# PSUM bank sharing in the tail: output projection, FFN products and down projection, with the final residual steps moved

A Trainium2 kernel in Tile, reviewed for correctness before it was run.

## The reference

~~~python
import math
import jax, jax.numpy as jnp
from jax import lax
import numpy as np
D_MODEL = 1024
BATCH = 1
SEQ = 1024
DEPTH = 1
GRID_W = 64
CTX_LEN = 256
D_HYENA = 512
HYENA_ORDER = 2
FILTER_EMB = 33
FILTER_WIDTH = 64
FILTER_TARGET = 1e-2
FAST_DECAY_PCT = 0.3
SLOW_DECAY_PCT = 1.5
N_HEADS = 4
HEAD_DIM = 64
D_ATTN = N_HEADS * 2 * HEAD_DIM
ROPE_BASE = 10000.0
Q_BLOCK = 128
D_FF = ((8 * D_MODEL + 3 * 256 - 1) // (3 * 256)) * 256
EPS = 1e-6
OFF_Q = (HYENA_ORDER + 1) * D_HYENA
OFF_K = OFF_Q + D_ATTN
OFF_V = OFF_K + D_ATTN
OFF_G = OFF_V + D_ATTN
N_COLS = OFF_G + 2 * D_MODEL
kernel_name = 'hybrid_hyena_diffattn_dit_block'
def rmsnorm(x, g):
    xf = x.astype(jnp.float32)
    y = xf * lax.rsqrt(jnp.mean(xf * xf, axis=-1, keepdims=True) + EPS)
    return (y * g.astype(jnp.float32)).astype(x.dtype)
def modulate(h, shift, scale):
    return h * (1.0 + scale) + shift
def short_conv(u, w, b):
    L = u.shape[1]
    up = jnp.pad(u, ((0, 0), (1, 1), (0, 0)))
    return up[:, :L] * w[0] + up[:, 1:L + 1] * w[1] + up[:, 2:] * w[2] + b
def hyena_filters(L, fw1, fb1, fw2, fb2, fw3, fb3, ffreq):
    f32 = jnp.float32
    bands = (FILTER_EMB - 1) // 2
    t = jnp.linspace(0.0, 1.0, L, dtype=f32)[:, None]
    w = (2.0 * math.pi / L) * jnp.arange(L, dtype=f32)[:, None]
    fr = jnp.linspace(1e-4, bands - 1, bands, dtype=f32)[None, :]
    z = jnp.concatenate([t, jnp.cos(fr * w), -jnp.sin(fr * w)], axis=-1)
    freq = ffreq.astype(f32)
    hdn = jnp.sin(freq * (z @ fw1.astype(f32) + fb1.astype(f32)))
    hdn = jnp.sin(freq * (hdn @ fw2.astype(f32) + fb2.astype(f32)))
    h = (hdn @ fw3.astype(f32) + fb3.astype(f32)).reshape(L, HYENA_ORDER, 2, D_HYENA)
    deltas = jnp.abs(jnp.linspace(math.log(FILTER_TARGET) / SLOW_DECAY_PCT,
                                  math.log(FILTER_TARGET) / FAST_DECAY_PCT, D_HYENA, dtype=f32))
    h = h * jnp.exp(-t * deltas)[:, None, None, :]
    h_fwd, h_bwd = h[:, :, 0], h[:, :, 1]
    circ = jnp.concatenate([h_fwd, jnp.zeros((1, HYENA_ORDER, D_HYENA), f32), h_bwd[:0:-1]], axis=0)
    return jnp.fft.rfft(circ, axis=0)
def fftconv(u, hk, dbias):
    L = u.shape[1]
    uf = u.astype(jnp.float32)
    y = jnp.fft.irfft(jnp.fft.rfft(uf, n=2 * L, axis=1) * hk[None], n=2 * L, axis=1)[:, :L]
    return (y + uf * dbias.astype(jnp.float32)).astype(u.dtype)
def hyena_branch(u, conv_w, conv_b, fw1, fb1, fw2, fb2, fw3, fb3, ffreq, dbias):
    L = u.shape[1]
    u = short_conv(u, conv_w, conv_b)
    parts = jnp.split(u, HYENA_ORDER + 1, axis=-1)
    hk = hyena_filters(L, fw1, fb1, fw2, fb2, fw3, fb3, ffreq)
    z = parts[0]
    for n in range(HYENA_ORDER):
        z = parts[n + 1] * fftconv(z, hk[:, n], dbias[n])
    return z
def _rotate(x, pos):
    half = x.shape[-1] // 2
    inv = ROPE_BASE ** (-jnp.arange(half, dtype=jnp.float32) / half)
    ang = pos.astype(jnp.float32)[:, None] * inv[None, :]
    cos = jnp.cos(ang)[None, :, None, None, :].astype(x.dtype)
    sin = jnp.sin(ang)[None, :, None, None, :].astype(x.dtype)
    x1, x2 = x[..., :half], x[..., half:]
    return jnp.concatenate([x1 * cos - x2 * sin, x1 * sin + x2 * cos], axis=-1)
def rope_2d(x, row, col):
    h = x.shape[-1] // 2
    return jnp.concatenate([_rotate(x[..., :h], row), _rotate(x[..., h:], col)], axis=-1)
def diff_attention(q, k, v, lam):
    B, H, _, Lq, d = q.shape
    nb = Lq // Q_BLOCK
    qb = jnp.moveaxis(q.reshape(B, H, 2, nb, Q_BLOCK, d), 3, 0)
    scale = HEAD_DIM ** -0.5
    def block(qi):
        s = jnp.einsum('bhiqd,bhikd->bhiqk', qi, k).astype(jnp.float32) * scale
        p = jax.nn.softmax(s, axis=-1)
        a = (p[:, :, 0] - lam * p[:, :, 1]).astype(v.dtype)
        return jnp.einsum('bhqk,bhkv->bhqv', a, v)
    o = lax.map(block, qb)
    return jnp.moveaxis(o, 0, 2).reshape(B, H, Lq, 2 * d)
def heads_out(o, subln_g, lam_init):
    B, H, L, dv = o.shape
    o = rmsnorm(o, subln_g) * (1.0 - lam_init)
    return o.transpose(0, 2, 1, 3).reshape(B, L, H * dv)
def swiglu(h, w_gate, w_up, w_down):
    return (jax.nn.silu(h @ w_gate) * (h @ w_up)) @ w_down
def setup_inputs(seed: int = 0) -> dict:
    key = jax.random.key(seed)
    ks = jax.random.split(key, 40)
    f32 = jnp.float32
    def nrm(i, shape, s):
        return jax.random.normal(ks[i], shape, f32) * s
    return {
        'x': nrm(0, (BATCH, SEQ, D_MODEL), 1.0),
        'c': nrm(1, (BATCH, D_MODEL), 1.0),
        'ctx': nrm(2, (BATCH, CTX_LEN, D_MODEL), 1.0),
        'c_ctx': nrm(3, (D_MODEL,), 1.0),
        'w_ada': nrm(4, (DEPTH, D_MODEL, 6 * D_MODEL), 0.5 * D_MODEL ** -0.5),
        'b_ada': nrm(5, (DEPTH, 6 * D_MODEL), 0.01),
        'g_mix_pre': 1.0 + nrm(6, (DEPTH, D_MODEL), 0.05),
        'g_mix_post': 1.0 + nrm(7, (DEPTH, D_MODEL), 0.05),
        'g_ffn_pre': 1.0 + nrm(8, (DEPTH, D_MODEL), 0.05),
        'g_ffn_post': 1.0 + nrm(9, (DEPTH, D_MODEL), 0.05),
        'w_in': nrm(10, (DEPTH, D_MODEL, N_COLS), D_MODEL ** -0.5),
        'hy_conv_w': nrm(11, (DEPTH, 3, (HYENA_ORDER + 1) * D_HYENA), 0.5),
        'hy_conv_b': nrm(12, (DEPTH, (HYENA_ORDER + 1) * D_HYENA), 0.01),
        'hy_f_w1': nrm(13, (DEPTH, FILTER_EMB, FILTER_WIDTH), FILTER_EMB ** -0.5),
        'hy_f_b1': nrm(14, (DEPTH, FILTER_WIDTH), 0.1),
        'hy_f_w2': nrm(15, (DEPTH, FILTER_WIDTH, FILTER_WIDTH), FILTER_WIDTH ** -0.5),
        'hy_f_b2': nrm(16, (DEPTH, FILTER_WIDTH), 0.1),
        'hy_f_w3': nrm(17, (DEPTH, FILTER_WIDTH, HYENA_ORDER * 2 * D_HYENA), 0.03 * FILTER_WIDTH ** -0.5),
        'hy_f_b3': nrm(18, (DEPTH, HYENA_ORDER * 2 * D_HYENA), 0.003),
        'hy_f_freq': 1.0 + nrm(19, (DEPTH, FILTER_WIDTH), 0.05),
        'hy_bias': nrm(20, (DEPTH, HYENA_ORDER, D_HYENA), 1.0),
        'lambda_q1': nrm(21, (DEPTH, HEAD_DIM), 0.1),
        'lambda_k1': nrm(22, (DEPTH, HEAD_DIM), 0.1),
        'lambda_q2': nrm(23, (DEPTH, HEAD_DIM), 0.1),
        'lambda_k2': nrm(24, (DEPTH, HEAD_DIM), 0.1),
        'att_subln_g': 1.0 + nrm(25, (DEPTH, 2 * HEAD_DIM), 0.05),
        'w_hy_up': nrm(26, (DEPTH, D_HYENA, D_MODEL), D_HYENA ** -0.5),
        'w_att_up': nrm(27, (DEPTH, D_ATTN, D_MODEL), D_ATTN ** -0.5),
        'w_out': nrm(28, (DEPTH, D_MODEL, D_MODEL), D_MODEL ** -0.5),
        'w_ffn_gate': nrm(29, (DEPTH, D_MODEL, D_FF), D_MODEL ** -0.5),
        'w_ffn_up': nrm(30, (DEPTH, D_MODEL, D_FF), D_MODEL ** -0.5),
        'w_ffn_down': nrm(31, (DEPTH, D_FF, D_MODEL), D_FF ** -0.5),
    }
def reference(x, c, ctx, c_ctx, w_ada, b_ada, g_mix_pre, g_mix_post, g_ffn_pre, g_ffn_post,
              w_in, hy_conv_w, hy_conv_b, hy_f_w1, hy_f_b1, hy_f_w2, hy_f_b2, hy_f_w3, hy_f_b3,
              hy_f_freq, hy_bias, lambda_q1, lambda_k1, lambda_q2, lambda_k2, att_subln_g,
              w_hy_up, w_att_up, w_out, w_ffn_gate, w_ffn_up, w_ffn_down):
    B, L, D = x.shape
    C = ctx.shape[1]
    rows = L // GRID_W
    row = jnp.repeat(jnp.arange(rows, dtype=jnp.int32), GRID_W)
    col = jnp.tile(jnp.arange(GRID_W, dtype=jnp.int32), rows)
    f32 = jnp.float32
    for layer in range(DEPTH):
        last = layer == DEPTH - 1
        hy_p = (hy_conv_w[layer], hy_conv_b[layer], hy_f_w1[layer], hy_f_b1[layer], hy_f_w2[layer],
                hy_f_b2[layer], hy_f_w3[layer], hy_f_b3[layer], hy_f_freq[layer], hy_bias[layer])
        ada = jax.nn.silu(c) @ w_ada[layer] + b_ada[layer]
        sh1, sc1, g1, sh2, sc2, g2 = jnp.split(ada[:, None, :], 6, axis=-1)
        ada_c = jax.nn.silu(c_ctx) @ w_ada[layer] + b_ada[layer]
        csh1, csc1, cg1, csh2, csc2, cg2 = jnp.split(ada_c, 6, axis=-1)
        lam_init = 0.8 - 0.6 * math.exp(-0.3 * layer)
        lam = (jnp.exp(jnp.sum(lambda_q1[layer].astype(f32) * lambda_k1[layer].astype(f32)))
               - jnp.exp(jnp.sum(lambda_q2[layer].astype(f32) * lambda_k2[layer].astype(f32))) + lam_init)
        hc = modulate(rmsnorm(ctx, g_mix_pre[layer]), csh1, csc1)
        if last:
            kv_c = hc @ w_in[layer][:, OFF_K:OFF_G]
        else:
            proj_c = hc @ w_in[layer]
            kv_c = proj_c[..., OFF_K:OFF_G]
        k_c = kv_c[..., :D_ATTN].reshape(B, C, N_HEADS, 2, HEAD_DIM)
        v_c = kv_c[..., D_ATTN:].reshape(B, C, N_HEADS, 2 * HEAD_DIM)
        h = modulate(rmsnorm(x, g_mix_pre[layer]), sh1, sc1)
        proj = h @ w_in[layer]
        y_hy = hyena_branch(proj[..., :OFF_Q], *hy_p) @ w_hy_up[layer]
        q = rope_2d(proj[..., OFF_Q:OFF_K].reshape(B, L, N_HEADS, 2, HEAD_DIM), row, col)
        k = rope_2d(proj[..., OFF_K:OFF_V].reshape(B, L, N_HEADS, 2, HEAD_DIM), row, col)
        v = proj[..., OFF_V:OFF_G].reshape(B, L, N_HEADS, 2 * HEAD_DIM)
        k_all = jnp.concatenate([k, k_c], axis=1).transpose(0, 2, 3, 1, 4)
        v_all = jnp.concatenate([v, v_c], axis=1).transpose(0, 2, 1, 3)
        o = diff_attention(q.transpose(0, 2, 3, 1, 4), k_all, v_all, lam)
        y_att = heads_out(o, att_subln_g[layer], lam_init) @ w_att_up[layer]
        g_hy, g_att = jnp.split(jax.nn.sigmoid(proj[..., OFF_G:]), 2, axis=-1)
        mixed = (g_hy * y_hy + g_att * y_att) @ w_out[layer]
        x = x + g1 * rmsnorm(mixed, g_mix_post[layer])
        hf = modulate(rmsnorm(x, g_ffn_pre[layer]), sh2, sc2)
        f = swiglu(hf, w_ffn_gate[layer], w_ffn_up[layer], w_ffn_down[layer])
        x = x + g2 * rmsnorm(f, g_ffn_post[layer])
        if not last:
            qc = proj_c[..., OFF_Q:OFF_K].reshape(B, C, N_HEADS, 2, HEAD_DIM).transpose(0, 2, 3, 1, 4)
            oc = diff_attention(qc, k_c.transpose(0, 2, 3, 1, 4), v_c.transpose(0, 2, 1, 3), lam)
            yc_att = heads_out(oc, att_subln_g[layer], lam_init) @ w_att_up[layer]
            yc_hy = hyena_branch(proj_c[..., :OFF_Q], *hy_p) @ w_hy_up[layer]
            gc_hy, gc_att = jnp.split(jax.nn.sigmoid(proj_c[..., OFF_G:]), 2, axis=-1)
            mixed_c = (gc_hy * yc_hy + gc_att * yc_att) @ w_out[layer]
            ctx = ctx + cg1 * rmsnorm(mixed_c, g_mix_post[layer])
            hfc = modulate(rmsnorm(ctx, g_ffn_pre[layer]), csh2, csc2)
            fc = swiglu(hfc, w_ffn_gate[layer], w_ffn_up[layer], w_ffn_down[layer])
            ctx = ctx + cg2 * rmsnorm(fc, g_ffn_post[layer])
    return x
_drawn_inputs = setup_inputs
def setup_inputs(seed=0):
    import zlib
    import numpy as np
    out = dict(_drawn_inputs(seed))
    spreads = {}
    factors = {'b_ada': 3.126,
     'g_mix_pre': 3.073,
     'g_mix_post': 3.656,
     'g_ffn_pre': 3.005,
     'g_ffn_post': 3.797,
     'hy_conv_b': 8.0,
     'hy_f_freq': 8.0,
     'lambda_q1': 8.0,
     'lambda_k1': 8.0,
     'lambda_q2': 5.571,
     'lambda_k2': 3.468,
     'att_subln_g': 27.782}
    for name, (base, spread) in spreads.items():
        noise = np.random.default_rng([zlib.crc32(name.encode()), seed]).standard_normal(out[name].shape)
        drawn = base * np.exp(spread * noise) if base else spread * noise
        out[name] = __import__('jax').numpy.asarray(drawn.astype(out[name].dtype))
    for name, factor in factors.items():
        out[name] = (out[name] * factor).astype(out[name].dtype)
    return out
~~~

## The kernel before

This version deadlocked:

~~~text
DeadlockException: Deadlock detected!
Tile om_9438 (needed by I-9439, InstTensorCopy from kernel.py::926) is waiting for a slot of tag 'om' (without tag= or offset=, a tile's tag is its name) of pool 'out' (bufs=8); all of that tag's slots are held by om_8791, om_8830, om_8869, om_8908, om_8947, om_8986, om_9025, om_9064.
Tile bc_9396 (needed by I-9397, InstMatmult from kernel.py::147) is waiting for a slot of tag 'acc' of pool 'pacc2' (bufs=6); all of that tag's slots are held by ps_9086, ps_9146, ps_9232, ps_9269, ps_9306, ps_9368.
Tile whi_9540 (needed by I-9542, InstTensorCopy from kernel.py::950) is waiting for a slot of tag 'whi' (without tag= or offset=, a tile's tag is its name) of pool 'wring' (bufs=2); all of that tag's slots are held by whi_9455, whi_9494.
Tile wraw_9605 (needed by I-9606, InstDMACopy from kernel.py::99) is waiting for a slot of tag 'wraw' (without tag= or offset=, a tile's tag is its name) of pool 'wring' (bufs=2); all of that tag's slots are held by wraw_9536, wraw_9538.
If the tiles on a line above must be live at the same time, raise bufs= for their tag or give some of them another tag.
  line 1284, in kernel: with tile.TileContext(nc) as tc:
~~~

Parts that the change does not touch are left out, as marked.

~~~python
import math
import numpy as np
import concourse.bass as bass
import concourse.tile as tile
from concourse import mybir
from concourse.masks import make_identity
F32 = mybir.dt.float32
F32R = mybir.dt.float32r
I32 = mybir.dt.int32
AF = mybir.ActivationFunctionType
ALU = mybir.AluOpType
AX = mybir.AxisListType
PSUM = bass.MemoryType.PSUM
DRAM = bass.MemoryType.DRAM
P = 128
L, D, C, DFF = 1024, 1024, 256, 2816
KD = D // P
NMIN = 40
NF = DFF // P
NH = 4
NG1 = 8
ORDER = 'MFAX04SBabstpGHw15qx26ry37zUV'
NQUAD, NPAIR, NGEN = 4, 4, 8
NP = 5
NWA = 5
NWB = 1
NA1, NA2, OMA = 16, 1, 1
NHK, NUT = 3, 2
NKB = 3
NS, NTR = 3, 2
NHY = 6
FILL3 = ((10, 0), (1, 11), (2, 12), (3, 4, 5))
NGT = 16
NAB = 2
NGB = 12
UPO = (0, 0, 1, 1)
AP1 = 0
FCUT = (1, 0, 0, 0)
# ... lines 39 to 42 left out
NHS = 12
NC11 = 3
LA = 1
SQB = 3
EPS = 1e-6
SQ = math.sqrt(0.5)
MAGIC = 12582912.0
# ... lines 50 to 52 left out
LAM_INIT = 0.8 - 0.6
V_BADA, V_GMPRE, V_GMPOST, V_GFPRE, V_GFPOST = 0, 48, 56, 64, 72
V_CW, V_CB, V_DB, V_SUB = 80, 116, 128, 136
NV = 137
def block_kernel(tc, xT, ctxT, cvec, cT, wada1, wada, vecs, lamv, dbias, zT, fw1, fw2, fv, fw3, decay, mfs, mis, rope,
                 win, wup, wout, wgate, wupf, wdown, outT):
    nc = tc.nc
    V, A, G, T = nc.vector, nc.scalar, nc.gpsimd, nc.tensor
    HSE = V
    LO = [V]
    CE = ((V,), (V,), (V,), (V,), (V,))
    SE = (V,)
    QE = (V,)
    M2ENG = V
    RENG, RLENG = V, G
# ... lines 68 to 82 left out
    def pool(name, bufs=1, side=None, **k):
        return tc.tile_pool(name=name, bufs=bufs, side=side, **k)
# ... lines 85 to 87 left out
    ident = cp.tile([P, P], F32, name="ident")
    make_identity(nc, ident)
    ones = cp.tile([P, P], F32, name="ones")
    G.memset(ones, 1.0)
    vec = cp.tile([P, NV], F32, name="vec")
    nc.sync.dma_start(out=vec, in_=vecs)
    cols = cp.tile([P, 64], F32, name="cols")
    lamc = cp.tile([P, 4], F32, name="lamc")
    mcol = cp.tile([P, 48], F32, name="mcol")
    def wload_raw(src, nk=8):
        raw = wp.tile([P, nk * P], F32, tag="wraw", bufs=2, name="wraw")
# ... lines 99 to 102 left out
    def wsplit(raw, nk=8, neng=None):
        hi = wp.tile([P, nk * P], F32R, tag="whi", bufs=2, name="whi")
        lo = wp.tile([P, nk * P], F32R, tag="wlo", bufs=2, name="wlo")
# ... lines 106 to 117 left out
    def ada_tile(dstcol, sbc, j, tag_pool, nb=NWA):
        w = tag_pool.tile([P, D], F32, tag="wada", bufs=nb, name="wada_t")
# ... lines 120 to 130 left out
    def rstd_dg(pt, acc, n, dim, sp, tag, bufs, dtag="dg"):
        nb = n // P
        ss = pt.tile([P, 512], F32, tag=tag, bufs=bufs, name="ss")
        for b in range(nb):
            T.matmul(out=ss[:, b:b + 1], lhsT=acc[:, b * P:(b + 1) * P], rhs=ones[:, 0:1], start=True, stop=True)
        r = sp.tile([P, 4], F32, tag="rs", bufs=2, name="rs")
        m = sp.tile([P, 4], F32, tag="rs_m", bufs=2, name="rs_m")
        q = sp.tile([P, 4], F32, tag="rs_q", bufs=2, name="rs_q")
        ts(m[:, :nb], ss[:, :nb], 1.0 / dim, EPS, ALU.mult, ALU.add)
        rsqrt_tail(r[:, :nb], m[:, :nb], q[:, :nb])
        dg = sp.tile([P, n], F32, tag=dtag, bufs=1, name="dg")
# ... lines 142 to 144 left out
    def diag_bc(pt, dg, n, tag, bufs):
        bc = pt.tile([P, 512], F32, tag=tag, bufs=bufs, name="bc")
        T.matmul(out=bc[:, :n], lhsT=ones, rhs=dg, start=True, stop=True)
        return bc
    def rstd_bc(pt, acc, n, dim, sp, tag, bufs):
        return diag_bc(pt, rstd_dg(pt, acc, n, dim, sp, tag, bufs), n, tag, bufs)
    hstack = contextlib.ExitStack()
    hp = hstack.enter_context(pool("h", side="left"))
    h_hi = [None] * KD
    h_lo = [None] * KD
    kspec = [[dp.tile([P, 8, 512], F32, name=f"kspec{o}{c}") for c in range(2)] for o in range(2)]
    praw = [dp.tile([P, L], F32, name=f"praw{i}") for i in range(12)]
    graw = [dp.tile([P, L], F32, name=f"graw{i}") for i in range(16)]
    zs = [[dp.tile([P, L], F32R, name=f"zs{j}{i}") for i in range(4)] for j in range(2)]
    qs = [[dp.tile([P, L], F32R, name=f"qs{j}{i}") for i in range(4)] for j in range(2)]
    ks = [[dp.tile([P, L + C], F32R, name=f"ks{j}{i}") for i in range(4)] for j in range(2)]
    vs = [[dp.tile([P, 10, P], F32R, name=f"vs{j}{i}") for i in range(4)] for j in range(2)]
    ys = [dp.tile([P, L], F32, name=f"ys{i}") for i in range(4)]
    yn = [[dp.tile([P, L], F32R, name=f"yn{j}{i}") for i in range(3)] for j in range(2)]
    gstk = contextlib.ExitStack()
    gpl = gstk.enter_context(pool("gt", side="left"))
    pacc = gstk.enter_context(pool("pacc", bufs=2, side="right", space=PSUM))
    fstack = contextlib.ExitStack()
    fp = fstack.enter_context(pool("fft", side="right"))
    pf = fstack.enter_context(pool("pf", bufs=6, side="left", space=PSUM))
    def quad(name="quad"):
        return fp.tile([P, 4, 512], F32, tag="quad", bufs=NQUAD, name=name)
    def pair(name="pair"):
        return fp.tile([P, 2, 512], F32, tag="pair", bufs=NPAIR, name=name)
    def psf(name="psf"):
        return pf.tile([P, 512], F32, tag="f", bufs=6, name=name)
    RE, IM = slice(0, 256), slice(256, 512)
    SLOT = {0: 0, 2: 1, 1: 2, 3: 3}
# ... lines 178 to 199 left out
    def sd_from_psum(p0, p1, S, D, slot):
        xb = fp.tile([P, 512], F32, tag="xb", bufs=2, name="xb")
        A.copy(out=xb, in_=p1)
        tt(S[:, slot], p0, xb, ALU.add)
        tt(D[:, slot], p0, xb, ALU.subtract)
    def gscale(dst, gcol, sccol):
        ts(dst, sccol, 1.0, gcol, ALU.add, ALU.mult)
    fstk = contextlib.ExitStack()
    fl = fstk.enter_context(pool("filt", side="right"))
    mf = fp.tile([P, 8, 2, P], F32, name="mf")
    mfn = fl.tile([P, 8, P], F32, name="mfn")
    hd_hi = fl.tile([65, L], F32R, name="hd_hi")
    hd_lo = fl.tile([65, L], F32R, name="hd_lo")
    fvt = fl.tile([P, 4], F32, name="fvt")
    w1 = fl.tile([33, 64], F32, name="w1")
    w2 = fl.tile([P, 64], F32, name="w2")
    zt = fp.tile([P, L], F32, tag="pair", bufs=NPAIR, name="zt")[0:33, :]
# ... lines 217 to 221 left out
    hdf = fp.tile([P, L], F32, tag="pair", bufs=NPAIR, name="hdf")[0:65, :]
    hd1 = fp.tile([P, L], F32, tag="pair", bufs=NPAIR, name="hd1")[:, 0:512]
    G.memset(hdf[64:65, :], 1.0)
    csil = cp.tile([P, KD, 2], F32, name="csil")
    nc.sync.dma_start(out=csil, in_=cT)
    act(csil, csil, AF.Silu)
    def ada_rows(hh):
        ap2 = [pacc.tile([P, 512], F32, tag="acc", name="ada_ps") for z in range(2)]
        for q in range(KD):
            w = hp.tile([P, D], F32, tag="hh", bufs=8, name="w_ada")
# ... lines 232 to 236 left out
    def ada_cols(hh, ap2):
        arow = fp.tile([P, L], F32, tag="pair", bufs=NPAIR, name="arow")[0:2, :]
        for z in range(2):
            A.copy(out=arow[:, z * 512:(z + 1) * 512], in_=ap2[z][0:2, :])
        apt = psf("apt")
        for z in range(8):
# ... lines 243 to 252 left out
    def sin_arg(ps, bcol):
        ys_ = fp.tile([P, 4, 512], F32, tag="quad", bufs=NQUAD, name="sy")
# ... lines 255 to 271 left out
    for n in range(2):
        act(hdf[0:64, n * 512:(n + 1) * 512], y[n * 64:(n + 1) * 64, :], AF.Sin)
    A.copy(out=hd_hi, in_=hdf)
    tt(hd_lo, hdf, f(hd_hi), ALU.subtract)
    xk = []
    def load_x(ks):
        for k in ks:
            xk.append(hp.tile([P, L], F32, tag="hx", bufs=8, name="xk"))
# ... lines 280 to 287 left out
    def load_mf():
        matrices(mf, mfs, lambda: wp.tile([P, 1024], F32, tag="wraw", bufs=2, name="mraw"))
        act(mfn, mf[:, :, 1], AF.Copy, scale=-1.0)
    def mfm(part, r):
        return mfn[:, r] if part == 2 else mf[:, r, part]
    fg = fstk.enter_context(pool("fgen", side="right"))
    def filter_spec(o, c):
        fr = fp.tile([P, 512], F32, tag="xb", bufs=2, name="fr")[0:65, :]
# ... lines 296 to 298 left out
        fh = fg.tile([65, 512], F32R, tag="fh", bufs=1, name="fh")
        fo = fg.tile([65, 512], F32R, tag="fo", bufs=1, name="fo")
        A.copy(out=fh, in_=fr)
        tt(fo, fr, f(fh), ALU.subtract)
        dbt = fg.tile([1, 256], F32, tag="dbt", bufs=1, name="dbt")
        nc.scalar.dma_start(out=dbt, in_=dbias[o:o + 1, c * 256:(c + 1) * 256])
        gen = [None] * 8
        def make(r):
            dec = fg.tile([P, 256], F32, tag="dec", bufs=6, name="dec")
# ... lines 308 to 312 left out
            x = fg.tile([P, 512], F32, tag="gx", bufs=NGEN, name="gx")
# ... lines 314 to 336 left out
    def x_stats():
        acc = fp.tile([P, L], F32, tag="quad", bufs=NQUAD, name="acc")
        act(acc, xk[0], AF.Square)
        for k in range(1, KD):
            sq = fp.tile([P, L], F32, tag="pair", bufs=NPAIR, name="sq")
            act(sq, xk[k], AF.Square)
            tt(acc, acc, sq, ALU.add)
        ss = psf()
        for b in range(8):
            T.matmul(out=ss[:, b:b + 1], lhsT=acc[:, b * P:(b + 1) * P], rhs=ones[:, 0:1], start=True, stop=True)
        rq = cp.tile([P, 24], F32, name="rq")
        ts(rq[:, 0:8], ss[:, 0:8], 1.0 / D, EPS, ALU.mult, ALU.add)
        rsqrt_tail(rq[:, 8:16], rq[:, 0:8], rq[:, 16:24])
        for n in range(2):
            dg = gpl.tile([P, 512], F32, tag="gt", bufs=2, name="dg")
            for b in range(4):
                ts(dg[:, b * P:(b + 1) * P], ident, rq[:, 8 + n * 4 + b:9 + n * 4 + b], None, ALU.mult, ALU.bypass)
            bc = psf("bc")
            T.matmul(out=bc, lhsT=ones, rhs=dg, start=True, stop=True)
            bcs.append(bc)
    def x_scale(k):
        for n in range(2):
            sl = slice(n * 512, (n + 1) * 512)
            tt(xk[k][:, sl], xk[k][:, sl], bcs[n], ALU.mult)
    def modulate(k):
        x = fp.tile([P, L], F32, tag="pair", bufs=NPAIR, name="ht")
        act(x, xk[k], AF.Identity, bias=cols[:, k:k + 1], scale=mcol[:, k:k + 1])
        h_hi[k] = hp.tile([P, L], F32R, tag="hh", bufs=8, name="h_hi")
        A.copy(out=h_hi[k], in_=x)
        h_lo[k] = hp.tile([P, L], F32R, tag="hx", bufs=8, name="h_lo")
        tt(h_lo[k], x, f(h_hi[k]), ALU.subtract)
# ... lines 368 to 375 left out
    SD = {}
    def filter_mid(i):
        make, sd = cur[i]
        S, D_ = SD[i] = quad(), quad()
# ... lines 380 to 385 left out
    def filter_mid2(i):
        make, sd = cur[i]
        S, D_ = SD[i]
        sd(1, S, D_)
        sd(3, S, D_)
    def filter_end(i):
        o, c = todo[i]
        S, D_ = SD[i]
        X = quad()
        dft8_even(S, -1, X)
        nc.sync.dma_start(out=kspec[o][c][:, 0:4], in_=X)
        X = quad()
        dft8_odd(D_, -1, X)
        nc.sync.dma_start(out=kspec[o][c][:, 4:8], in_=X)
    def raw_tile(m, dst, ps_tile=None, gt_tile=None):
        whi, wlo = wload(win[m])
        for n in range(2):
            ps = ps_tile() if ps_tile else pacc.tile([P, 512], F32, tag="acc", name="ps")
            proj(ps, whi, wlo, hx[n])
            gt = gt_tile() if gt_tile else gpl.tile([P, 512], F32, tag="gt", bufs=2, name="gt")
            A.copy(out=gt, in_=ps)
            nc.sync.dma_start(out=dst[:, n * 512:(n + 1) * 512], in_=gt)
    start = dict(
        A=lambda: ada_ps.update({0: ada_rows(0)}), B=lambda: ada_ps.update({1: ada_rows(1)}),
        a=lambda: ada_cols(0, ada_ps[0]), b=lambda: ada_cols(1, ada_ps[1]),
        X=lambda: load_x(range(KD)), M=load_mf, S=x_stats,
        s=lambda: [x_scale(k) for k in range(4)], t=lambda: [x_scale(k) for k in range(4, KD)],
        G=lambda: [modulate(k) for k in range(4)], H=lambda: [modulate(k) for k in range(4, KD)],
        U=lambda: raw_tile(0, praw[0]), V=lambda: raw_tile(1, praw[1]),
# ... lines 415 to 421 left out
    hy = contextlib.ExitStack()
    yp = hy.enter_context(pool("hy", side="right"))
    def hyena_conv(m, dst):
        raw = yp.tile([P, L + 2], F32, tag="cv", bufs=1, name="cv")
# ... lines 426 to 433 left out
    mi = yp.tile([P, 8, 2, P], F32, name="mi")
    matrices(mi, mis, lambda: yp.tile([P, 1024], F32, tag="hk", bufs=NHK, name="mraw"))
    def fftconv(u, o, c, p, filler):
        by_r = lambda t: t.rearrange("p h (a r) -> p h r a", r=8)
        S, D_ = quad(), quad()
        for r in (0, 2, 1, 3):
            pt = psf()
            for j, rr in enumerate((r, r + 4)):
                for h in range(2):
                    T.transpose(out=pt[:, j * 256 + h * P:j * 256 + (h + 1) * P], in_=by_r(u)[:, h, rr], identity=ident)
            ut = yp.tile([P, 512], F32, tag="ut", bufs=NUT, name="ut")
            A.copy(out=ut, in_=pt)
            pp = []
            for j in range(2):
# ... lines 448 to 455 left out
        def times_k(X, half):
            for b in range(2):
                kk = yp.tile([P, 2, 512], F32, tag="hk", bufs=NHK, name="kk")
# ... lines 459 to 474 left out
        S, D_ = quad(), quad()
# ... lines 476 to 479 left out
        def finish(r, Hs):
# ... lines 481 to 485 left out
            yt = fp.tile([P, 512], F32, tag="xb", bufs=2, name="yt")
            A.copy(out=yt, in_=ps)
            pq = psf()
            for h in range(2):
# ... lines 490 to 494 left out
        H = quad()
# ... lines 496 to 499 left out
        H = quad()
# ... lines 501 to 504 left out
    def hyena_out(c, z):
        for h in range(2):
            hi = yp.tile([P, L], F32R, tag="hk", bufs=NHK, name="zhi")
            lo = yp.tile([P, L], F32R, tag="hk", bufs=NHK, name="zlo")
            A.copy(out=hi, in_=z[:, h])
            tt(lo, z[:, h], f(hi), ALU.subtract)
            rawdma(zs[0][c * 2 + h], hi)
            rawdma(zs[1][c * 2 + h], lo)
    def part(o, c):
        p = yp.tile([P, 2, L], F32, tag="u", bufs=3, name="u")
# ... lines 515 to 540 left out
    at = contextlib.ExitStack()
    ap = at.enter_context(pool("att", side="right"))
    pa = at.enter_context(pool("pa", bufs=1, side="left", space=PSUM))
    pcs = contextlib.ExitStack()
    pc = [pcs.enter_context(pool("pc", bufs=4 - NTR, side="left", space=PSUM))]
    def pacc_tile(name="ps"):
        if pc:
            return pc[0].tile([P, 512], F32, tag="acc", name=name)
        return psS.tile([P, 512], F32, tag="accb", bufs=NAB, name=name)
    lamt = ap.tile([P, 256], F32, name="lamt")
# ... lines 551 to 559 left out
    rp = ap.tile([P, 2, L], F32, name="rp")
    nc.scalar.dma_start(out=rp, in_=rope)
    ssall = ap.tile([P, 32], F32, name="ssall")
    swap = [i ^ 16 for i in range(32)]
    def v_out(hd, vT, t0, nt):
        pt = pa.tile([P, 512], F32, tag="tr", bufs=NTR, name="pt")
        for b in range(nt):
            T.transpose(out=pt[:, b * P:(b + 1) * P], in_=vT[:, b * P:(b + 1) * P], identity=ident)
        vh = ap.tile([P, 512], F32R, tag="hl", bufs=6, name="vh")
        vl = ap.tile([P, 512], F32R, tag="hl", bufs=6, name="vl")
        A.copy(out=vh[:, :nt * P], in_=pt[:, :nt * P])
        tt(vl[:, :nt * P], pt[:, :nt * P], f(vh[:, :nt * P]), ALU.subtract)
        rawdma(vs[0][hd][:, t0:t0 + nt], vh[:, :nt * P].rearrange("p (b v) -> p b v", v=P))
        rawdma(vs[1][hd][:, t0:t0 + nt], vl[:, :nt * P].rearrange("p (b v) -> p b v", v=P))
    def ctx_k(hd, whi, wlo):
        ps = pacc_tile()
        proj(ps[:, :C], whi, wlo, chx)
        kh = ap.tile([P, 512], F32R, tag="hl", bufs=6, name="kh")
        kl = ap.tile([P, 512], F32R, tag="hl", bufs=6, name="kl")
        A.copy(out=kh[:, :C], in_=ps[:, :C])
        tt(kl[:, :C], ps[:, :C], f(kh[:, :C]), ALU.subtract)
        rawdma(ks[0][hd][:, L:L + C], kh[:, :C])
        rawdma(ks[1][hd][:, L:L + C], kl[:, :C])
    def ctx_v(hd, whi, wlo):
        ps = pacc_tile()
        proj(ps[:, :C], whi, wlo, chx)
        vT = ap.tile([P, 512], F32, tag="raw", bufs=3, name="vT")
        A.copy(out=vT[:, :C], in_=ps[:, :C])
        v_out(hd, vT, 8, 2)
    def qk_tile(m, dst, ctx=None):
        whi, wlo = wload(win[m])
        for n in range(2):
# ... lines 592 to 594 left out
            sw = ap.tile([P, 512], F32, tag="raw", bufs=3, name="sw")
            V.stream_shuffle(out=sw, in_=ps, mask=swap)
            t1 = ap.tile([P, 512], F32, tag="t1", bufs=2, name="t1")
# ... lines 598 to 600 left out
            hi = ap.tile([P, 512], F32R, tag="hl", bufs=6, name="qhi")
            lo = ap.tile([P, 512], F32R, tag="hl", bufs=6, name="qlo")
            A.copy(out=hi, in_=t1)
            tt(lo, t1, f(hi), ALU.subtract, RLENG)
            rawdma(dst[0][:, sl], hi)
# ... lines 606 to 608 left out
    def v_tile(hd, ctx=None):
        whi, wlo = wload(win[20 + hd])
        for n in range(2):
            ps = pacc_tile()
            proj(ps, whi, wlo, hx[n])
            vT = ap.tile([P, 512], F32, tag="raw", bufs=3, name="vT")
            A.copy(out=vT, in_=ps)
            v_out(hd, vT, n * 4, 4)
        if ctx:
# ... lines 618 to 622 left out
    cstk = contextlib.ExitStack()
    xp = cstk.enter_context(pool("ctx", side="right"))
    sc2 = xp.tile([P, D], F32, name="sc2")
    cx = xp.tile([P, KD, C], F32, name="cx")
    nc.scalar.dma_start(out=cx, in_=ctxT)
    silu_bc(sc2, nc.scalar)
    csq = xp.tile([P, KD, C], F32, name="csq")
    act(csq, cx, AF.Square)
    for k in (4, 2, 1):
        tt(csq[:, 0:k], csq[:, 0:k], csq[:, k:2 * k], ALU.add)
    bc = rstd_bc(pa, csq[:, 0], C, D, xp, "tr", NTR)
    tt(cx, cx, bc[:, :C].unsqueeze(1).broadcast_to([P, KD, C]), ALU.mult)
    c_hi = xp.tile([P, KD, C], F32R, name="c_hi")
    c_lo = xp.tile([P, KD, C], F32R, name="c_lo")
    for k in range(KD):
        ts(cx[:, k], cx[:, k], mcol[:, 8 + k:9 + k], cols[:, 48 + k:49 + k], ALU.mult, ALU.add)
        A.copy(out=c_hi[:, k], in_=cx[:, k])
        tt(c_lo[:, k], cx[:, k], f(c_hi[:, k]), ALU.subtract)
    chx = [(c_hi[:, k], c_lo[:, k]) for k in range(KD)]
# ... lines 642 to 652 left out
    pc.clear()
    a2 = at.enter_context(pool("att2", side="right"))
    psS = at.enter_context(pool("psS", side="left", space=PSUM))
    def load_head(hd):
        KS = []
        for i in range(2):
            KS.append(a2.tile([P, L + C], F32R, tag="KS", bufs=NKB, name="KS"))
            for j in range(2):
                rawdma(KS[i][j * 64:(j + 1) * 64], ks[j][hd][i * 64:(i + 1) * 64])
        VH = a2.tile([P, 10, P], F32R, tag="VH", bufs=NKB, name="VH")
        VL = a2.tile([P, 10, P], F32R, tag="VH", bufs=NKB, name="VL")
# ... lines 664 to 666 left out
    def attn_group(hd, hl, qg, mid):
        KS, VH, VL = hl
        Q = []
        for j in range(2):
            q = a2.tile([P, 2, 256], F32R, tag="Q", bufs=4, name="Q")
# ... lines 672 to 676 left out
        for qt in range(2):
            st_ = a2.tile([P, 12], F32, tag="st", bufs=4, name="st_")
            pp = []
            for i in range(2):
                pr = a2.tile([P, L + C], F32, tag="P", bufs=NP, name="pr")
                prev = None
                for c, (c0, cn) in enumerate(((0, 512), (512, 512), (1024, 256))):
                    S = psS.tile([P, 512], F32, tag="S", bufs=NS, name="S")
# ... lines 685 to 700 left out
        pv = pa.tile([P, 512], F32, tag="pv", bufs=1, name="pv")
        for kp in range(5):
            pt = pa.tile([P, 512], F32, tag="tr", bufs=NTR, name="pt")
            for b in range(2):
                for qt in range(2):
                    kt = 2 * kp + b
                    T.transpose(out=pt[:, b * 256 + qt * P:b * 256 + (qt + 1) * P],
                                in_=av[qt][:, kt * P:(kt + 1) * P], identity=ident)
            ah = a2.tile([P, 512], F32R, tag="ah", bufs=2, name="ah")
            al = a2.tile([P, 512], F32R, tag="al", bufs=3, name="al")
            A.copy(out=ah, in_=pt)
            tt(al, pt, f(ah), ALU.subtract)
            for b in range(2):
                kt = 2 * kp + b
# ... lines 715 to 718 left out
        ov = a2.tile([P, 256], F32, tag="ov", bufs=2, name="ov")
        A.copy(out=ov, in_=pv[:, :256])
        nc.sync.dma_start(out=ys[hd][:, qg * 256:(qg + 1) * 256], in_=ov)
        sq = a2.tile([P, 256], F32, tag="osq", bufs=1, name="osq")
# ... lines 723 to 730 left out
    def open_mix():
        hstack.close()
        zp = ms_.enter_context(pool("zmix", side="left"))
        left["zp"] = zp
        left["mix"] = [zp.tile([P, L], F32, name=f"mix{m}") for m in range(8)]
        left["zs"] = contextlib.ExitStack()
        zq = left["zs"].enter_context(pool("zq", side="left"))
        left["z"] = [[zq.tile([P, L], F32R, name=f"z{j}{i}") for i in range(4)] for j in range(2)]
        for j in range(2):
            for i in range(4):
                rawdma(left["z"][j][i], zs[j][i])
    def up_tile(m, b, src, acc_pool):
        whi, wlo = wload(wup[m][:, b * 512:(b + 1) * 512], 4)
        mix = left["mix"][m]
        for n in range(2):
            sl = slice(n * 512, (n + 1) * 512)
            g = []
            for j in range(2 * b):
                g.append(left["gp"].tile([P, 512], F32, tag="g", bufs=NGB, name="g"))
# ... lines 750 to 753 left out
    def hy_up(m, acc_pool):
        for n, sl, g, ps, mix in up_tile(m, 0, left["z"], acc_pool):
            A.copy(out=mix[:, sl], in_=ps)
    def y_rstd(hd, pool_):
        cs = slice(hd * 8, hd * 8 + 8)
        w = pool_.tile([P, 24], F32, tag="yrs", bufs=2, name="yrs")
        ts(w[:, 0:8], ssall[:, cs], 1.0 / P, EPS, ALU.mult, ALU.add)
        rsqrt_tail(w[:, 8:16], w[:, 0:8], w[:, 16:24])
        ts(rs[:, cs], w[:, 8:16], 1.0 - LAM_INIT, None, ALU.mult, ALU.bypass)
    def y_scale(hd, n, yr, dg, bcp):
        for b in range(4):
            c0 = hd * 8 + n * 4 + b
            ts(dg[:, b * P:(b + 1) * P], ident, rs[:, c0:c0 + 1], None, ALU.mult, ALU.bypass)
        T.matmul(out=bcp, lhsT=ones, rhs=dg, start=True, stop=True)
        stt(yr, yr, vec[:, V_SUB:V_SUB + 1], bcp, ALU.mult, ALU.mult)
    def y_norm(hd):
        y_rstd(hd, a2)
        for n in range(2):
            sl = slice(n * 512, (n + 1) * 512)
            yr = ap.tile([P, 512], F32, tag="raw", bufs=3, name="yr")
            nc.sync.dma_start(out=yr, in_=ys[hd][:, sl])
            dg = ap.tile([P, 512], F32, tag="t1", bufs=2, name="dg")
            y_scale(hd, n, yr, dg, pacc_tile())
            hi = ap.tile([P, 512], F32R, tag="hl", bufs=6, name="yhi")
            lo = ap.tile([P, 512], F32R, tag="hl", bufs=6, name="ylo")
            A.copy(out=hi, in_=yr)
            tt(lo, yr, f(hi), ALU.subtract)
            rawdma(yn[0][hd][:, sl], hi)
            rawdma(yn[1][hd][:, sl], lo)
    rs = cp.tile([P, 32], F32, name="rs32")
# ... lines 784 to 786 left out
    for j in range(NGT, 16):
        gt_tile = lambda: ap.tile([P, 512], F32, tag="raw", bufs=3, name="gt")
# ... lines 789 to 809 left out
    mx = contextlib.ExitStack()
    mk = mx.enter_context(pool("mixkeep", side="right"))
    yst = contextlib.ExitStack()
    mp = yst.enter_context(pool("mix", side="right"))
    pacc = root.enter_context(pool("pacc2", bufs=6, space=PSUM))
    def pacc2(name="ps"):
        return pacc.tile([P, 512], F32, tag="acc", name=name)
    yt_ = [[mp.tile([P, L], F32R, name=f"y{j}{i}") for i in range(4)] for j in range(2)]
    yr = mp.tile([P, L], F32, name="yr")
# ... lines 819 to 822 left out
    for n in range(2):
        dg = mp.tile([P, 512], F32, tag="dg", bufs=2, name="dg")
        sl = slice(n * 512, (n + 1) * 512)
        y_scale(NH - 1, n, yr[:, sl], dg, pacc2("bcp"))
    A.copy(out=yt_[0][NH - 1], in_=yr)
    tt(yt_[1][NH - 1], yr, f(yt_[0][NH - 1]), ALU.subtract)
    for m in range(NHY, 8):
        hy_up(m, pacc2)
    mixh = [mk.tile([P, L], F32R, name=f"mh{i}") for i in range(8)]
    mixl = [mk.tile([P, L], F32R, name=f"ml{i}") for i in range(8)]
    left["zs"].close()
    left["gp"] = yst.enter_context(pool("gates", side="right"))
    def att_up(m):
        for n, sl, g, ps, mix in up_tile(m, 1, yt_, pacc2):
            act(g[0], g[0], AF.Sigmoid)
            act(g[1], g[1], AF.Sigmoid)
            tt(mix[:, sl], mix[:, sl], g[0], ALU.mult)
            tt(g[1], g[1], ps, ALU.mult)
            tt(mix[:, sl], mix[:, sl], g[1], ALU.add)
            A.copy(out=mixh[m][:, sl], in_=mix[:, sl])
            tt(mixl[m][:, sl], mix[:, sl], f(mixh[m][:, sl]), ALU.subtract)
            yield
# ... lines 845 to 848 left out
    yst.close()
    ms_.close()
    def bank(name="ps"):
        return pacc.tile([P, 512], F32, tag="acc", bufs=6, name=name)
    rt = root.enter_context(pool("tail", side="left"))
    ws_ = contextlib.ExitStack()
    mp = ws_.enter_context(pool("out", side="left"))
    sc3 = mp.tile([P, D], F32, name="sc3")
    silu_bc(sc3)
    jobs = list(range(16 + NA1, 48))
    def xc(name):
        return rt.tile([P, 512], F32, tag="xc", bufs=16, name=name)
    def split_tile(pool_, tag, bufs):
        return [pool_.tile([P, 512], F32R, tag=tag, bufs=bufs, name=tag) for _ in range(2)]
    def sq_acc(accq, src, first, sp_, tag="sqt", eng=V):
        if first:
            act(accq, src, AF.Square)
        else:
            s = sp_.tile([P, 512], F32, tag=tag, bufs=SQB if tag == "sqt" else 1, name="sqt")
            act(s, src, AF.Square)
            tt(accq, accq, s, ALU.add, eng)
    def post_norm(bc, outs, gcol, x_in, after):
        for k in range(KD):
            stt(outs[k], outs[k], mcol[:, gcol + k:gcol + k + 1], bc, ALU.mult, ALU.mult)
            tt(outs[k], outs[k], x_in[k], ALU.add)
            after(k)
    x2d = dp.tile([P, KD, L], F32, name="x2d")
    ad = [[dp.tile([P, L], F32R, name=f"ad{j}{m}") for m in range(NF)] for j in range(2)]
    xh = [[xc("xh") for k in range(KD)] for n in range(2)]
    X0 = [None] * KD
    def split_to(pair_, src, eng):
        A.copy(out=pair_[0], in_=src)
        tt(pair_[1], src, f(pair_[0]), ALU.subtract, eng)
    om_of = [None, None]
    accq_of = [None, None]
    def between(n):
        sl = slice(n * 512, (n + 1) * 512)
        om = om_of[n]
        dg = rstd_dg(pacc, accq_of[n], 512, D, mp, "acc", 6)
        yield
        acc2 = mp.tile([P, 512], F32, tag="accq", bufs=2, name="accq")
        def after(k):
            sq_acc(acc2, om[k], k == 0, mp, eng=QE[k % len(QE)])
            nc.sync.dma_start(out=x2d[:, k, sl], in_=om[k])
        post_norm(diag_bc(pacc, dg, 512, "acc", 6), om, 16, xh[n], after)
        yield
        dg = rstd_dg(pacc, acc2, 512, D, mp, "acc", 6)
        yield
        bc = diag_bc(pacc, dg, 512, "acc", 6)
        for k in range(KD):
            stt(xh[n][k], om[k], mcol[:, 24 + k:25 + k], bc, ALU.mult, ALU.mult)
            sh = cols[:, 24 + k:25 + k]
            if n == 0:
                X0[k] = split_tile(rt, "hfa", 16)
                act(X0[k][0], xh[n][k], AF.Identity, bias=sh)
                stt(X0[k][1], xh[n][k], sh, f(X0[k][0]), ALU.add, ALU.subtract)
            else:
                act(xh[n][k], xh[n][k], AF.Identity, bias=sh)
        yield
    for n in range(2):
        sl = slice(n * 512, (n + 1) * 512)
        accq_of[n] = accq = mp.tile([P, 512], F32, tag="accq", bufs=2, name="accq")
        for k in range(KD):
            nc.sync.dma_start(out=xh[n][k], in_=xT[k][:, sl])
        late = []
        om_of[n] = om = []
        for m in range(8):
            whi, wlo = wload(wout[m])
            ps = bank()
            proj(ps, whi, wlo, [(mixh[k][:, sl], mixl[k][:, sl]) for k in range(8)])
            sq_acc(accq, ps, m == 0, mp)
            late.append(ps)
            if n == 1 and m in S0:
                next(mid)
            if n == 0 or m >= S0[3]:
                for q in late:
                    o = mp.tile([P, 512], F32, tag="om", bufs=8, name="om")
                    A.copy(out=o, in_=q)
                    om.append(o)
                late = []
            for j in jobs[:NA2 if n == 0 else 1]:
                ada_tile(cols[:, j:j + 1], sc3, j, mp, NWB)
            jobs = jobs[NA2 if n == 0 else 1:]
        if n == 0:
# ... lines 933 to 938 left out
    ff = contextlib.ExitStack()
    gp = ff.enter_context(pool("ffn", side="right"))
    NH2 = NF // 2
    class Sets:
        n = 0
        def add(self, src, eng=None):
            c = slice(self.n % 2 * 512, self.n % 2 * 512 + 512)
            if self.n % 2 == 0:
                self.t = [wp.tile([P, 1024], F32R, tag=t, bufs=2, name=t) for t in ("whi", "wlo")]
            self.n += 1
            hi, lo = self.t[0][:, c], self.t[1][:, c]
            A.copy(out=hi, in_=src)
            tt(lo, src, f(hi), ALU.subtract, eng or V)
            return hi, lo
# ... lines 953 to 974 left out
    def hidden(g, t, k, sl):
        tt(g, g, t, ALU.mult)
        hi = t.bitcast(F32R)
        A.copy(out=hi, in_=g)
        lo = g.bitcast(F32R)
        tt(lo, g, f(hi), ALU.subtract)
        rawdma(ad[0][k][:, sl], hi)
        rawdma(ad[1][k][:, sl], lo)
    def keep1(j, b):
        p1[j] = gp.tile([P, 512], F32, tag="p1", bufs=NHS, name="p1")
        A.copy(out=p1[j], in_=b)
    def fin11(j, b):
        i, mat = j // 2, j % 2
        c = gp.tile([P, 512], F32, tag="c11", bufs=NC11, name="c11")
# ... lines 989 to 1004 left out
    XT = {1: X0[0:4], 2: X0[4:8]}
    fcp = []
    def combos():
        B11, B21, B12, B22 = xh[0][0:4], xh[0][4:8], xh[1][0:4], xh[1][4:8]
        for k in range(4):
            act(B11[k], B11[k], AF.Identity, bias=cols[:, 24 + k:25 + k])
# ... lines 1011 to 1026 left out
    def prep(j, head=False):
# ... lines 1028 to 1032 left out
        s1, s2, s4 = [fc.tile([P, 512], F32, tag=f"s{q}", bufs=1, name=f"s{q}") for q in (1, 2, 4)]
# ... lines 1034 to 1038 left out
    NJ = NF
# ... lines 1040 to 1058 left out
    def down_raw(t):
        if t < len(pieces):
            n, z, q = pieces[t]
            raws[t] = wp.tile([P, 1024], F32, tag="wraw", bufs=2, name="wraw")
# ... lines 1063 to 1074 left out
    for g, (j, p) in enumerate(flat):
        if g in S1:
            next(mid)
            if g == S1[3]:
                ws_.close()
                fc = ff.enter_context(pool("ffc", side="left"))
                RA, RB, RC = (rt, "hfa", 16), (gp, "hfb", 16), (fc, "hfc", 24)
                mix = combos()
        if g in S2:
            next(mix)
        if g < nhead and p == 2 and j + 2 < NHS:
            src[j + 2] = prep(j + 2, True)
        if g == nhead - LA:
            src[0] = prep(0)
        if g >= nhead and p == 7 and j + 1 < NJ:
            src[j + 1] = prep(j + 1)
        need(g + LA)
        b = bank("pj")
        product(b, wset.pop(g), XT[p])
        if p == 1:
            keep1(j, b)
        elif p in (5, 7):
            keep[p] = xc("kp") if j < NHS else gp.tile([P, 512], F32, tag="p1", bufs=NHS, name="kp")
            A.copy(out=keep[p], in_=b)
        elif p == 2:
            fin11(j, b)
        elif p == 3:
            b3 = b
        elif p == 6:
            u2 = p1.pop(j)
            tt(u2, u2, b, ALU.add)
# ... lines 1106 to 1111 left out
        else:
            tt(u2, u2, b, ALU.add)
            out_block(j, 2, u2)
        if 14 <= j < 18 and p in (5, 2):
            down_load(0, 2 * (j - 14) + (p == 2))
        if j == NF - 1 and p == 3:
            for i in range(8, 16):
                down_load(0, i)
    ssq = cp.tile([P, 64], F32, name="ssq")
    gbc = [fc.tile([P, 512], F32, tag=f"s{q}", bufs=1, name="gbc") for q in (1, 2)]
    om = {}
    def down_gain():
        for z in range(2):
            dg = fc.tile([P, 512], F32, tag="s4", bufs=1, name="dg")
            for k in range(4):
                ts(dg[:, k * P:(k + 1) * P], ident, mcol[:, 32 + 4 * z + k:33 + 4 * z + k], None, ALU.mult, ALU.bypass)
            A.copy(out=gbc[z], in_=diag_bc(pacc, dg, 512, "tr", 2))
    def final(n, last):
        s0, s1, m, r, q = [ssq[:, 32 * n + 4 * i:32 * n + 4 * i + 4] for i in range(5)]
        tt(m, s0, s1, ALU.add)
        ts(m, m, 1.0 / D, EPS, ALU.mult, ALU.add)
        rsqrt_tail(r, m, q)
        dg = fc.tile([P, 512], F32, tag="s4", bufs=1, name="dg")
        for b in range(4):
            ts(dg[:, b * P:(b + 1) * P], ident, r[:, b:b + 1], None, ALU.mult, ALU.bypass)
        yield
        for b in range(4):
            cs = slice(n * 512 + b * P, n * 512 + (b + 1) * P)
            for z in range(2):
                pt = bank("pt") if last else pacc.tile([P, 512], F32, tag="tr", bufs=2, name="pt")
                for k in range(4):
                    T.matmul(out=pt[:, k * P:(k + 1) * P], lhsT=om[n, b, z][:, k * P:(k + 1) * P],
                             rhs=dg[:, b * P:(b + 1) * P], start=True, stop=True)
                x2 = x2t[n, b, z]
                tt(x2, x2, pt, ALU.add)
                nc.sync.dma_start(out=outT[4 * z:4 * z + 4, :, cs].rearrange("k p c -> p k c"),
                                  in_=x2.rearrange("p (k c) -> p k c", k=4))
            yield
    x2t = {}
    def load_x2(n):
        for b in range(4):
            for z in range(2):
                x2t[n, b, z] = gp.tile([P, 512], F32, tag="hfb", bufs=16, name="x2")
# ... lines 1155 to 1159 left out
    for i in range(16, 20):
        down_load(0, i)
    done = iter(())
    for t, (n, z, q) in enumerate(pieces):
        down_raw(t + 2)
        down_split(t + 1)
        if q == 0:
            acc = [bank() for b in range(4)]
        w = wdn.pop(t)
        steps = [(kk, i) for i in range(3) for kk in range(2)]
        steps = [(b, *u) for b in range(4) for u in steps] if q == NH2 - 1 else [(b, *u) for u in steps for b in range(4)]
        for b, kk, i in steps:
            T.matmul(out=acc[b].rearrange("p (m c) -> p m c", m=4),
                     lhsT=A_of[n][2 * q + kk][i == 1][:, b * P:(b + 1) * P], rhs=w[i == 2][:, kk],
                     start=q == 0 and (kk, i) == (0, 0), stop=q == NH2 - 1 and (kk, i) == (1, 2))
        if n == 0 and z == 0:
            if q == 1:
                for i in range(20, 22):
                    down_load(0, i)
                down_gain()
            elif 2 <= q < 9:
                for i in range(2):
                    down_load(1, 2 * (q - 2) + i)
        if n == 0 and z == 1 and 5 <= q < 9:
            for i in range(2):
                down_load(1, 14 + 2 * (q - 5) + i)
        if n == 1 and z == 0:
            if q == 0:
                load_x2(0)
                next(done)
            elif q in (3, 4, 5, 6):
                next(done)
            elif q == 8:
                load_x2(1)
        if q == NH2 - 1:
            for b in range(4):
                sq = gp.tile([P, 512], F32, tag="c11", bufs=NC11, name="sq")
                act(sq, acc[b], AF.Square, accum_out=ssq[:, 32 * n + 4 * z + b:32 * n + 4 * z + b + 1])
                om[n, b, z] = gp.tile([P, 512], F32, tag="p1", bufs=NHS, name="om")
                tt(om[n, b, z], acc[b], gbc[z], ALU.mult)
            if z == 1:
                done = final(n, n == 1)
    for _ in done:
        pass
    ff.close()
    root.close()
def f32r(v):
    b = v.astype(np.float32).view(np.uint32)
# ... lines 1208 to 1269 left out
_ARGS = ["xT", "ctxT", "cvec", "cT", "wada1", "wada", "vecs", "lamv", "dbias", "zT", "fw1", "fw2", "fv", "fw3", "decay", "mfs", "mis", "rope",
         "win", "wup", "wout", "wgate", "wupf", "wdown"]
def kernel(**inputs):
# ... lines 1273 to 1278 left out
    for name in _ARGS:
        arr = np.ascontiguousarray(vals[name])
        arrays[name] = arr
        args.append(nc.dram_tensor(name, arr.shape, mybir.dt.from_np(arr.dtype), kind="ExternalInput").ap())
    out = nc.dram_tensor("outT", (KD, P, L), F32, kind="ExternalOutput").ap()
# ... lines 1284 to 1289 left out
~~~

## The change

The tail's PSUM pool becomes one ring of eight `acc` banks instead of six `acc` banks and two `tr` banks. The second half of the output projection can then hold its six finished row blocks in PSUM while `between(0)` still takes banks for its statistics and broadcasts. `down_gain` and `final` draw from the same ring. The final steps for the first half run at pieces 4 and 6 of the next pass, and the remainder runs just before the last pass takes its four accumulators.

~~~diff
--- before.py
+++ after.py
@@ -810,9 +810,9 @@
     mx = contextlib.ExitStack()
     mk = mx.enter_context(pool("mixkeep", side="right"))
     yst = contextlib.ExitStack()
     mp = yst.enter_context(pool("mix", side="right"))
-    pacc = root.enter_context(pool("pacc2", bufs=6, space=PSUM))
+    pacc = root.enter_context(pool("pacc2", bufs=8, space=PSUM))
     def pacc2(name="ps"):
         return pacc.tile([P, 512], F32, tag="acc", name=name)
     yt_ = [[mp.tile([P, L], F32R, name=f"y{j}{i}") for i in range(4)] for j in range(2)]
     yr = mp.tile([P, L], F32, name="yr")
@@ -848,9 +848,9 @@
             next(ups[i])
     yst.close()
     ms_.close()
     def bank(name="ps"):
-        return pacc.tile([P, 512], F32, tag="acc", bufs=6, name=name)
+        return pacc.tile([P, 512], F32, tag="acc", bufs=8, name=name)
     rt = root.enter_context(pool("tail", side="left"))
     ws_ = contextlib.ExitStack()
     mp = ws_.enter_context(pool("out", side="left"))
     sc3 = mp.tile([P, D], F32, name="sc3")
@@ -883,19 +883,19 @@
     accq_of = [None, None]
     def between(n):
         sl = slice(n * 512, (n + 1) * 512)
         om = om_of[n]
-        dg = rstd_dg(pacc, accq_of[n], 512, D, mp, "acc", 6)
+        dg = rstd_dg(pacc, accq_of[n], 512, D, mp, "acc", 8)
         yield
         acc2 = mp.tile([P, 512], F32, tag="accq", bufs=2, name="accq")
         def after(k):
             sq_acc(acc2, om[k], k == 0, mp, eng=QE[k % len(QE)])
             nc.sync.dma_start(out=x2d[:, k, sl], in_=om[k])
-        post_norm(diag_bc(pacc, dg, 512, "acc", 6), om, 16, xh[n], after)
+        post_norm(diag_bc(pacc, dg, 512, "acc", 8), om, 16, xh[n], after)
         yield
-        dg = rstd_dg(pacc, acc2, 512, D, mp, "acc", 6)
+        dg = rstd_dg(pacc, acc2, 512, D, mp, "acc", 8)
         yield
-        bc = diag_bc(pacc, dg, 512, "acc", 6)
+        bc = diag_bc(pacc, dg, 512, "acc", 8)
         for k in range(KD):
             stt(xh[n][k], om[k], mcol[:, 24 + k:25 + k], bc, ALU.mult, ALU.mult)
             sh = cols[:, 24 + k:25 + k]
             if n == 0:
@@ -1124,10 +1124,10 @@
         for z in range(2):
             dg = fc.tile([P, 512], F32, tag="s4", bufs=1, name="dg")
             for k in range(4):
                 ts(dg[:, k * P:(k + 1) * P], ident, mcol[:, 32 + 4 * z + k:33 + 4 * z + k], None, ALU.mult, ALU.bypass)
-            A.copy(out=gbc[z], in_=diag_bc(pacc, dg, 512, "tr", 2))
-    def final(n, last):
+            A.copy(out=gbc[z], in_=diag_bc(pacc, dg, 512, "acc", 8))
+    def final(n):
         s0, s1, m, r, q = [ssq[:, 32 * n + 4 * i:32 * n + 4 * i + 4] for i in range(5)]
         tt(m, s0, s1, ALU.add)
         ts(m, m, 1.0 / D, EPS, ALU.mult, ALU.add)
         rsqrt_tail(r, m, q)
@@ -1137,9 +1137,9 @@
         yield
         for b in range(4):
             cs = slice(n * 512 + b * P, n * 512 + (b + 1) * P)
             for z in range(2):
-                pt = bank("pt") if last else pacc.tile([P, 512], F32, tag="tr", bufs=2, name="pt")
+                pt = bank("pt")
                 for k in range(4):
                     T.matmul(out=pt[:, k * P:(k + 1) * P], lhsT=om[n, b, z][:, k * P:(k + 1) * P],
                              rhs=dg[:, b * P:(b + 1) * P], start=True, stop=True)
                 x2 = x2t[n, b, z]
@@ -1160,8 +1160,11 @@
     for i in range(16, 20):
         down_load(0, i)
     done = iter(())
     for t, (n, z, q) in enumerate(pieces):
+        if n == 1 and z == 1 and q == 0:
+            for _ in done:
+                pass
         down_raw(t + 2)
         down_split(t + 1)
         if q == 0:
             acc = [bank() for b in range(4)]
@@ -1186,9 +1189,9 @@
         if n == 1 and z == 0:
             if q == 0:
                 load_x2(0)
                 next(done)
-            elif q in (3, 4, 5, 6):
+            elif q in (4, 6):
                 next(done)
             elif q == 8:
                 load_x2(1)
         if q == NH2 - 1:
@@ -1197,9 +1200,9 @@
                 act(sq, acc[b], AF.Square, accum_out=ssq[:, 32 * n + 4 * z + b:32 * n + 4 * z + b + 1])
                 om[n, b, z] = gp.tile([P, 512], F32, tag="p1", bufs=NHS, name="om")
                 tt(om[n, b, z], acc[b], gbc[z], ALU.mult)
             if z == 1:
-                done = final(n, n == 1)
+                done = final(n)
     for _ in done:
         pass
     ff.close()
     root.close()
~~~

## The check

The check is the build for the chip, then a run in the instruction-level simulator with its race detector on. The run must end, and the outputs must be finite and agree with the reference within bounds. The ways it can end:

A. it passes
B. a data race: two accesses to the same memory (SBUF, PSUM or DRAM) that nothing orders, a PSUM bank conflict among them
C. a semaphore race: a wait that different increments can meet, or an increment or clear that is not ordered with a wait and can change what the wait sees
D. deadlock or hang: instructions wait on each other for ever, whether the build finds the cycle, the simulator stops, or the run times out
E. NaN or inf turns up in an output or on the way
F. wrong values: finite, but they differ from the reference by more than the check allows
G. a read of memory that was never written or still holds another tile's data, or an access out of bounds
H. the build refuses the kernel: no space, an operand or instruction that the hardware rules do not allow, or a check of the builder such as low-precision accumulation
I. the chip stops the program with an error

## The review, before the run

**The cycle that stopped the earlier build.** The numbers in the message fix the schedule. The gaps between the six held `ps` tiles are 60, 86, 37, 37 and 62. These match step 1 of `between(0)` at m=0, step 2 at m=1, step 3 at m=4 and step 4 at m=5, so `S0` is (0, 1, 4, 5).

In the n=1 trip, `late` holds the banks of m=0..5, six in all. Step 4 then needs `bc`, and only its `stt(xh[n][k], om[k], ...)` frees the first half's `om` slots. With eight banks the peak is six `ps` plus one `bc`, seven of eight. Earlier peaks are two at m=0, three at m=1 and six at m=4.

The flush at m=5 runs after `next(mid)` in program order. All eight old `om` tiles have had their last reader by then, and the new ones fit `bufs=8`.

**Other tags in that loop.** For `accq` with two slots, `accq_of[0]` is last read in step 1 and `acc2` is first written in step 2. At most two are live together: `accq_of[0]` and `accq_of[1]` until step 1, then `accq_of[1]` and `acc2`. `dg` with one slot alternates write, read, write, read.

**Bank budget.** The old tail used 6 `acc` + 2 `tr` = 8 banks, and the new one uses 8 + 0. The Trainium skill's PSUM page gives eight 2 KiB banks per partition, and each `[P, 512]` F32 tile is one bank. The visible users of `tr` in this pool, `down_gain` and `final`, are both converted, and every visible `bufs=6` on its `acc` tag becomes 8. A leftover in an omitted line would be a build error.

**Down projection.**
- Four accumulators are live. `down_gain` adds two short-lived tiles at (0,0,1), a peak of six.
- At a pass boundary the old four are read by `act(sq, acc[b], ...)` and `tt(om[n, b, z], ...)` ahead of the first writes of the new four in program order.
- Each step of `final(0)` adds two `pt` tiles to four live accumulators, a peak of six.
- The drain at (1,1,0) writes four `pt` tiles ahead of the last accumulators. All their readers precede those accumulators in program order, so no cycle forms.

**Generator counts.** `final(0)` has one setup yield and four block yields. The calls are q=0 (setup), q=4 (b=0), q=6 (b=1), then the drain (b=2, 3). `done = final(n)` is rebound only at (1,1,10), after the drain. The closing loop runs `final(1)` whole. No block is lost or repeated.

**Tiles that live longer.**
- `om[0, 2..3, z]` now survive to (1,1,0). Tag `p1` has 12 slots, and eight old plus four new at (1,0,10) fit even with nothing freed.
- The `s4` diagonal of `final(0)` lives to the drain, and the next `s4` write comes in `final(1)`.
- `x2t[0, 2..3, z]`, four `hfb` tiles, are still live when `load_x2(1)` asks for eight at q=8. That is twelve of sixteen before counting any `A_of[1]` tiles in that ring. The ring assignment in `down_load` is not shown.
- If slots are short there, the load waits for `tt(x2, x2, pt, ALU.add)` and its store. Neither depends on `load_x2(1)`, so the wait ends.

This is the place that deserves the least trust.

**Accumulation flags.** Each accumulator has its own bank, with `start` only at q=0, first term, and `stop` at the last term. The `pt` and `ss` tiles use single start/stop matmuls on disjoint columns. These never add to an earlier partial sum, so clearing the bank's written bits does no harm.

**Ordering and values.** Tile generates all semaphores. `x2d` is a DRAM tile written by `between` and read by `load_x2`, so it is tracked. `late` is flushed in m order, so `om[k]` keeps its index. No arithmetic changes, and no new read precedes its write.

Remaining doubt lies in code after the old stopping point, which that build never finished scheduling.

A 0.75, B 0.03, C 0.01, D 0.11, E 0.01, F 0.04, G 0.01, H 0.03, I 0.01
Forecast: A

## The result

The version passed the check. It also gave the right result on a Trainium2 chip.

## Why

**The old cycle, in code order.** The tile numbers fix the trips.
- The six held `ps` tiles lie 60, 86, 37, 37 and 62 apart, so 37 is a plain trip.
- The first trip is two shorter, because `act(accq, src, AF.Square)` replaces a tile, an `act` and a `tt`. That leaves 25 extra entries after m=0 and 25 after m=4, which fits `rstd_dg` twice.
- The 49 extra after m=1 are `acc2`, `bc`, one matmul and 46 entries of `post_norm`.
- From the matmul I-9397, eight rounds of five entries (`stt`, two `split_tile` tiles, `act`, `stt`) reach 9437. The next number is `om_9438`.

So `bc_9396` is the `diag_bc` of step 4 in trip m=5, and `om_9438` is the first flush of `late` right after it.

The waiter `bc_9396` came first in code. Its holders, the `ps` tiles of m=0..5, are freed only by `A.copy(out=o, in_=q)` in the later flush. That flush needs `om` slots whose last readers are the eight `stt(xh[n][k], om[k], ...)`, which need `bc`. Six `ps` held all six `acc` slots, so nothing could move. The `whi` and `wraw` lines name tiles numbered later and fit work backed up behind this.

**Why eight is enough.** The demand is two banks at m=0, three at m=1, six at m=4 and seven at m=5. With `bufs=8`, `bc` gets a seventh slot and its readers release the old `om` tiles. Then `late` drains into eight `om` slots. By this count seven slots would also do (not run).

**Why the pool still fits.** The pool had six `acc` and two `tr` tiles, one bank each. The Trainium skill's PSUM page gives eight banks per partition. Both visible `tr` users, in `down_gain` and `final`, moved to `acc`. Raising the ring to eight while keeping `tr` would ask for ten (not run).

**The moved final steps.** `final(0)` yields once after setup and once per block. q=0 runs the setup, `elif q in (4, 6)` runs blocks 0 and 1, and the new `for _ in done` at (1,1,0) runs blocks 2 and 3. Without that drain, `done = final(n)` at (1,1,10) would discard blocks 2 and 3. Columns 256 to 511 of `outT` would then never be stored (not run).

**Banks in the down projection.** Four accumulators plus two `pt` tiles make six. At a pass end, `act(sq, acc[b], ...)` and `tt(om[n, b, z], ...)` read the old four and stand in code ahead of the first write of any later bank. The drain's four `pt` tiles are read by `tt(x2, x2, pt, ALU.add)` ahead of the new accumulators in code.

**Longer-lived SBUF tiles.** At (1,0,10), eight `om` tiles of n=0 and four of n=1 come to twelve, the size of `p1`, even with none freed. The four of (1,1,10) come after the drain has released all eight of n=0. Tag `s4` has one slot; the `dg` of `final(0)` is last read in the drain and the next is written in `final(1)`.

**Accumulation.** Each accumulator owns its bank, and `start` is set only at `q == 0 and (kk, i) == (0, 0)`. The `pt` and `ss` matmuls write disjoint columns and never accumulate, so clearing written-bits does not hurt them.

**Not settled.** No run separates the larger ring from the moved steps. The `down_load` ring assignment is in left-out lines, so it is open whether `load_x2(1)` ever waits for an `hfb` slot. The pass shows only that such a wait, if any, ends.

## On a chip

The skill's PSUM page says that the chip does not arbitrate two engines on one bank and quadrant but raises an error and may return wrong data, so a ring that now recycles all eight banks rests on the semaphores that Tile generates. The run on a Trainium2 chip gave the right result, which closes this for that run. Nothing shown covers repeated runs or other timing.

## The review in hindsight

The forecast was right. The deciding step was reading the gaps between the held `ps` tiles as steps of `between(0)`, then counting "six `ps` plus one `bc`, seven of eight". The distance from I-9397 to `om_9438` bears it out.

Two statements went further than their support. "A leftover in an omitted line would be a build error" has nothing shown behind it; no line or message says how a tag with two different `bufs` values is treated.

On the `hfb` ring the review says "Neither depends on `load_x2(1)`, so the wait ends." It looked at data only. The store of `x2` is issued with `nc.sync.dma_start`, and whether the load shares that queue is not visible. If it did, a blocked load ahead of the store would matter. The missing step was that Tile may move the ready store ahead of the waiting load.

## What to carry to other kernels

When a deadlock message lists holders, use the gaps between their numbers to find which trip each belongs to, then count live tiles at the waiter, including those that only later code frees. When banks move from one tag to another, recount all open PSUM pools together against the eight PSUM banks and convert every user. When generator steps are moved later, count yields against calls and make sure that the generator has no work left before its name is bound again. Also recount every ring whose tiles now live longer.
